# A change to a kernel

A Trainium2 kernel in raw Bass. Each change is traced through the code before it is run; then its result is given, and at the end why.

## The inputs

From the reference program:

~~~python
D_MODEL = 2048
BATCH = 1
SEQ = 256
DEPTH = 1
DEC_BATCH = 8
DEC_SEQ = 4
PAST_LEN = 2048
PAGE_SIZE = 128
RW_HEAD = 64
RW_WIDTH = D_MODEL // 2
RW_HEADS = RW_WIDTH // RW_HEAD
RW_DECAY_RANK = 64
RW_ICLR_RANK = 64
RW_COLS = 3 * RW_WIDTH + RW_DECAY_RANK + RW_ICLR_RANK
RW_SPLITS = (RW_WIDTH, 2 * RW_WIDTH, 3 * RW_WIDTH, 3 * RW_WIDTH + RW_DECAY_RANK)
GN_EPS = 64e-5
ML_HEADS = 4
ML_V_WIDTH = D_MODEL // 2
ML_QK_WIDTH = ML_V_WIDTH // 2
ML_DV = ML_V_WIDTH // ML_HEADS
ML_DQK = ML_QK_WIDTH // ML_HEADS
ML_CHUNK = 64
ML_COLS = 2 * ML_QK_WIDTH + 2 * ML_V_WIDTH + 2 * ML_HEADS
ML_SPLITS = (ML_QK_WIDTH, 2 * ML_QK_WIDTH, 2 * ML_QK_WIDTH + ML_V_WIDTH,
             2 * ML_QK_WIDTH + 2 * ML_V_WIDTH, 2 * ML_QK_WIDTH + 2 * ML_V_WIDTH + ML_HEADS)
POOL_WIDTH = D_MODEL // 2
POOL_WINDOWS = (2, 4, 8, 16)
POOL_GROUPS = len(POOL_WINDOWS)
POOL_GW = POOL_WIDTH // POOL_GROUPS
POOL_BUF = max(POOL_WINDOWS) - 1
N_BRANCH = 3
GATE_COLS = N_BRANCH * D_MODEL
~~~

The reference program's inputs, by name, type and shape:

~~~text
x_prompt: float32 [1, 256, 2048]
x_sample: float32 [8, 4, 2048]
cache_mem_k: float32 [1, 8, 256, 4, 128]
cache_mem_v: float32 [1, 8, 256, 4, 128]
state_rwkv_s: float32 [1, 8, 16, 64, 64]
state_rwkv_shift: float32 [1, 8, 3200]
state_mlstm_c: float32 [1, 8, 4, 128, 256]
state_mlstm_n: float32 [1, 8, 4, 128]
state_mlstm_m: float32 [1, 8, 4]
state_pool: float32 [1, 8, 15, 1024]
mem_prompt: float32 [1, 256, 2048]
g_mix: float32 [1, 2048]
w_in: float32 [1, 2048, 13448]
rw_mu: float32 [1, 3200]
rw_w0: float32 [1, 1024]
rw_w2: float32 [1, 64, 1024]
rw_a0: float32 [1, 1024]
rw_a2: float32 [1, 64, 1024]
rw_k_k: float32 [1, 1024]
rw_k_a: float32 [1, 1024]
rw_r_k: float32 [1, 1024]
rw_gn_w: float32 [1, 1024]
rw_gn_b: float32 [1, 1024]
ml_b_i: float32 [1, 4]
ml_b_f: float32 [1, 4]
ml_gn_w: float32 [1, 1024]
pool_w: float32 [1, 4, 256, 256]
pool_scale: float32 [1, 1024]
w_up_rwkv: float32 [1, 1024, 2048]
w_up_mlstm: float32 [1, 1024, 2048]
w_up_pool: float32 [1, 1024, 2048]
w_out: float32 [1, 2048, 2048]
g_xa: float32 [1, 2048]
g_mem: float32 [1, 2048]
xa_wq: float32 [1, 2048, 512]
xa_wk: float32 [1, 2048, 512]
xa_wv: float32 [1, 2048, 512]
xa_wo: float32 [1, 512, 2048]
g_moe: float32 [1, 2048]
moe_wr1: float32 [1, 2048, 4]
moe_br1: float32 [1, 4]
moe_wr2: float32 [1, 2048, 32]
moe_br2: float32 [1, 32]
moe_wg: float32 [1, 32, 2048, 256]
moe_wu: float32 [1, 32, 2048, 256]
moe_wd: float32 [1, 32, 256, 2048]
g_final: float32 [2048]
~~~

## The kernel

This version passes the check below. Parts that the changes do not touch are left out, as marked.

~~~python
from contextlib import ExitStack
import numpy as np
import concourse.bass as bass
from concourse import mybir
F32 = mybir.dt.float32
F32R = mybir.dt.float32r
ALU = mybir.AluOpType
ACT = mybir.ActivationFunctionType
AX = mybir.AxisListType
P = 128
D = 2048
KD = D // P
# ... lines 13 to 18 left out
RWT = 25
XW = 1 + NPR + NB * (1 + NL)
# ... lines 21 to 27 left out
WORK = 11680
FRONT = 11504
GATE_SLOT, UP_SLOT, OUT_SLOT = (1, 0), (2, 3), (1, 2, 0)
NE = 32
# ... lines 32 to 35 left out
def constants():
# ... lines 37 to 39 left out
    c["ident"] = (s == t)
    c["lt_le"] = np.concatenate([s < t, s <= t], 1)
# ... lines 42 to 44 left out
    c["ones"] = np.ones((P, P))
# ... lines 46 to 58 left out
    c["slot_id"] = np.tile(np.arange(NE), (P, 1))
    c["expert_id"] = np.tile(np.arange(NE), (P, 1))
    at, o = {}, 0
    for n, a in c.items():
        at[n] = (o, o + a.shape[1])
        o += a.shape[1]
    return np.concatenate([a.astype(np.float32) for a in c.values()], 1), at
CONST, CONST_AT = constants()
# ... lines 67 to 73 left out
class Steps:
    def __init__(self, ctx, nc, name, steps):
        self.sem = ctx.enter_context(nc.semaphore(name))
        self.steps = list(steps)
        assert len(set(self.steps)) == len(self.steps)
        self.place = {s: n + 1 for n, s in enumerate(self.steps)}
        self.n = len(self.steps)
        self.next = 0
        self.lap = 0
    def at(self, step, i=0):
        return (i + self.lap) * self.n + self.place[step]
    def done(self, ins, step):
        assert self.steps[self.next % self.n] == step, (step, self.steps[self.next % self.n])
        self.next += 1
        ins.then_inc(self.sem, 1)
    def left_out(self, eng, step, i, count=1):
        assert self.steps[self.next % self.n] == step
        eng.wait_ge(self.sem, self.at(step, i) - 1)
        self.next += count
        eng.sem_inc(self.sem, count)
NPAST = RWT * NB + KH * NB * BUF
def program(nc, A, O):
    with ExitStack() as ctx:
        at = {}
        def sb(name, shape, c=ctx):
            at[name] = -(-nc.sbuf_base // 32) * 32
            return c.enter_context(nc.sbuf_tensor(name, shape, F32))
        def rounded(name, shape, over, words=0):
            return nc.alloc_sbuf_tensor_at(name, shape, F32R, offset=at[over] + 4 * words)
        def placed(name, shape, over, words=0):
            return nc.alloc_sbuf_tensor_at(name, shape, F32, offset=at[over] + 4 * words)
        def sem(name, c=ctx):
            return c.enter_context(nc.semaphore(name))
# ... lines 107 to 111 left out
        ps = ctx.enter_context(nc.psum_tensor("ps", [P, 8, 512], F32))
        def K(name, rows=P, a=0, b=None, base=0):
            lo, hi = CONST_AT[name]
            return const[base:base + rows, lo + a:(hi if b is None else lo + b)]
# ... lines 116 to 126 left out
        with ExitStack() as mix:
            rwx = sb("rwx", [P, RWT, XW], mix)
# ... lines 129 to 131 left out
            x_h, x_l = rounded("x_high", [P, KD, T], "xn"), rounded("x_rest", [P, KD, T], "mrg")
            x_new = rounded("x_rest_late", [P, KD, T], "o_ml")
# ... lines 134 to 137 left out
            work = sb("work", [P, WORK], mix)
# ... lines 139 to 145 left out
def stage_front(nc, ctx0, A, O, env):
    ring, xn, mrg, ps, const, param, K, par, rwx, o_ml, o_pool, rounded, placed = (
        env[k] for k in "ring xn mrg ps const param K par rwx o_ml o_pool rounded placed".split())
    with ExitStack() as ctx:
        sem = lambda n: ctx.enter_context(nc.semaphore(n))
# ... lines 151 to 153 left out
        raw, w_rest = placed("w_raw", [P, SLOTS, KD, P], "ring"), rounded("w_rest", [P, SLOTS, KD, P], "ring")
        high = rounded("w_high", [P, 2, KD, P], "ring", 6144)
# ... lines 156 to 203 left out
        for h in H:
# ... lines 205 to 209 left out
            act_steps += [f"wp{h}", f"e{h}", f"c{h}", f"abs{h}"] + of_last("sq") + [f"cp{h}"] + ["sig"] * (h == 1) + of_last("root") + at_end("sq", "root")
            pool_steps += [f"add{h}{i}" for i in range(h + 1)] + [f"mean{h}", f"first{h}", f"d{h}"]
        q = Steps(ctx, nc, "f_pe", pe_steps)
        v = Steps(ctx, nc, "f_dve", dve_steps + ["o3"])
        a = Steps(ctx, nc, "f_act", act_steps)
        g_ = Steps(ctx, nc, "f_pool", pool_steps + ["pout", "ktm0", "ktm1", "gain", "y0", "o0", "ktm2", "y1", "o1", "ktm3", "y2", "o2", "y3"])
        def bank(t):
            return t if t < POOL_TILES else (2, 6)[t % 2]
        def tiles_at(h, place):
            first = O0 + 8 * h + sum(PLACES[:place])
            return range(first, first + PLACES[place])
        def outputs(t):
# ... lines 222 to 226 left out
            if t == LORA or t >= RW0:
                to = rwx[:, RWT - 1 if t == LORA else t - RW0, :]
# ... lines 229 to 296 left out
        def _(pe):
            mm, ident = nc.tensor.matmul, K("ident")
# ... lines 299 to 327 left out
            def turn_values(e):
# ... lines 329 to 331 left out
                for c in range(3):
                    n = P if c < 2 else NSM
                    b = (0, 1, 3, 4, 5, 7)[3 * e + c]
                    for j in range(4):
                        ins = nc.tensor.transpose(ps[0:n, b, j * P:(j + 1) * P], mlu[:, 8 + 4 * e + j, c * P:c * P + n], ident)
                    q.done(ins, f"vt{c}{e}")
            def scores(h):
# ... lines 339 to 349 left out
                sel = const[0:4, CONST_AT["head_row"][0] + h * P:CONST_AT["head_row"][0] + (h + 1) * P]
                mm(ps[:, 1, 0:T], sel, M, start=True, stop=True)
                mm(ps[:, 3, 0:T], sel, emt, start=True, stop=True)
                q.done(mm(ps[:, 3, T:T + NSM], sel, wprev[:, NPR:T], start=True, stop=True), f"b{h}")
                for c in range(3):
                    n = P if c < 2 else NSM
                    ins = nc.tensor.transpose(ps[0:n, 7, c * P:(c + 1) * P], kh[:, c * P:c * P + n], ident)
                q.done(ins, f"k{h}")
            def numerators(h):
# ... lines 359 to 366 left out
                one = K("ones")
                mm(ps[:, 1, 0:NPR], one, w0, start=True, stop=False)
                mm(ps[:, 1, P:NPR], one, w1, start=False, stop=False)
                mm(ps[:, 1, NPR:T], K("ones", NSM), wsm, start=False, stop=False)
# ... lines 371 to 378 left out
                for e in range(2):
                    ins = mm(ps[:, 4 + e, NPR:T], cq[:, e * P:(e + 1) * P], K("ident", NSM)[:, 0:NSM], start=False, stop=True)
                q.done(ins, f"n{h}")
            def prompt_state(h):
                pe.wait_ge(v.sem, v.at(f"k{h}"))
                for o, r0, r1 in ((ps[:, 7, 0:DV], vt[:, 0, h * DV:(h + 1) * DV], vt[:, 1, h * DV:(h + 1) * DV]),
                                  (ps[:, 7, DV:DV + 1], K("ones")[:, 0:1], K("ones")[:, 0:1])):
# ... lines 386 to 410 left out
            for t in range(O0):
# ... lines 412 to 414 left out
                if t == SUM_AFTER:
                    pe.wait_ge(constants_in, 16)
                    pe.wait_ge(squares, 2)
                    mm(ps[:, 7, 0:T], K("ones"), rstd[:, :], start=True, stop=True).then_inc(summed, 1)
                if t == GIF + 3:
                    pe.wait_ge(evac, GIF + 1)
                    q.done(mm(ps[0:4, 0, 0:T], const[0:8, CONST_AT["ident"][0] + 4:CONST_AT["ident"][0] + 8], gif[:, :],
                              start=True, stop=True), "fg")
                if t == GIF + 9:
                    pe.wait_ge(a.sem, a.at("ws"))
                    for c in range(3):
                        n = P if c < 2 else NSM
                        for i, r in enumerate((g, ws)):
                            ins = nc.tensor.transpose(ps[0:n, 7, c * 8 + 4 * i:c * 8 + 4 * i + 4], r[:, c * P:c * P + n],
                                                      K("ident", 4, 0, 4))
# ... lines 430 to 451 left out
        def _(act):
# ... lines 453 to 486 left out
            def root_of(h):
                act.wait_ge(v.sem, v.at(f"v{h}"))
                a.done(fn(mean[h][:, :], mean[h][:, :], ACT.Sqrt), f"root{h}")
# ... lines 490 to 557 left out
            fn(sout[:, :, :], rwx[:, :, NPR:XW:5], ACT.Copy).then_inc(shifted, 1)
        @block.vector
        def _(dve):
# ... lines 561 to 614 left out
            def weights(h):
# ... lines 616 to 626 left out
                for c in range(2):
                    tt(wts[:, c * NPR:c * NPR + P], wts[:, c * NPR:c * NPR + P], K("lt_le")[:, P:2 * P], ALU.mult)
# ... lines 629 to 664 left out
            def inverse_of(h):
                dve.wait_ge(a.sem, a.at(f"root{h}"))
# ... lines 667 to 720 left out
        def _(pool):
            tt, ts = nc.gpsimd.tensor_tensor, nc.gpsimd.tensor_scalar
            nc.gpsimd.memset(rwx[:, :, 0:1], 0.0)
            nc.gpsimd.memset(poolx[:, :, 0:BUF], 0.0)
            pool.wait_ge(past, 16)
            nc.gpsimd.tensor_copy(rwx[:, :, XW - 5 * NB:XW:5], past_in[:, 0:RWT * NB].rearrange("p (t b) -> p t b", b=NB))
# ... lines 727 to 796 left out
def stage_rwkv(nc, ctx0, A, O, env):
    ring, xn, mrg, ps, const, param, K, par, rwx, o_ml, o_pool, rounded, placed = (
        env[k] for k in "ring xn mrg ps const param K par rwx o_ml o_pool rounded placed".split())
    with ExitStack() as ctx:
        sem = lambda n: ctx.enter_context(nc.semaphore(n))
        sb = lambda n, s: ctx.enter_context(nc.sbuf_tensor(n, s, F32))
# ... lines 803 to 822 left out
        lora, rstd = rwx[:, RWT - 1, 0:T], env["rstd"]
        whole = ring[:, :, :].rearrange("p s n -> p (s n)")
        raw, w_up = (whole[:, lo:hi].rearrange("p (u k n) -> p u k n", u=2, n=P) for lo, hi in ((0, 4096), (6144, 8192)))
        w_rest, high = rounded("r_rest", [P, 2, KD, P], "ring"), rounded("r_high", [P, KD, P], "ring", 4096)
        x_h, x_old, x_new = env["x_h"], env["x_l"], env["x_new"]
        x_l, x_le = rounded("rx_low", [P, KD - 1, T], "ring", 8192), rounded("rx_low_end", [P, T], "x_low_end")
# ... lines 829 to 852 left out
        pe_steps += ["g0", "gs", "sa0", "sas", "y0", "ys", "s0", "g1", "H11", "sa1", "y1", "s1", "ds", "G11", "mean", "bonus", "var"]
        q = Steps(ctx, nc, "w_pe", pe_steps)
# ... lines 855 to 868 left out
        v = Steps(ctx, nc, "w_dve", dve_steps)
        act_steps = ["h00", "kksq", "tz", "ta", "root", "h01", "ek", "er", "ekap", "ec", "G00", "G01", "tr0", "tr1", "tr2", "h10"]
# ... lines 871 to 874 left out
        act_steps += ["g0", "gs", "sa0", "sas", "g1", "sa1", "ys", "G11", "sq", "groot"]
        a = Steps(ctx, nc, "w_act", act_steps)
# ... lines 877 to 879 left out
        g_ = Steps(ctx, nc, "w_pool", pool_steps + ["nx", "m1"])
# ... lines 881 to 942 left out
        def _(pe):
            mm, ident = nc.tensor.matmul, K("ident")
            pe.sem_inc(q.sem, q.n)
            with pe.Fori(0, N) as i:
# ... lines 947 to 994 left out
                for c in range(3):
# ... lines 996 to 998 left out
                    for j, src in enumerate((v_, kb[:, 0, :], kb[:, 1, :])):
                        ins = nc.tensor.transpose(ps[0:n, (5, 6, 2)[c], j * P:(j + 1) * P], src[:, c * P:c * P + n], ident)
# ... lines 1001 to 1028 left out
                for l in LV:
# ... lines 1030 to 1033 left out
                    for j in range(4):
                        ins = mm(ps[:, 6, j * P:(j + 1) * P], xm[:, l % 2, j, :], ident if l == 0 else tm[:, j, :],
                                 start=True, stop=True)
                    q.done(ins, f"z{l}")
                    if l == 0:
# ... lines 1039 to 1041 left out
                        for h in H:
                            ins = mm(ps[0:NSM, 4, h * NSM:(h + 1) * NSM], sxm[:, 0, h, :], K("ident", NSM)[:, 0:NSM], start=True, stop=True)
# ... lines 1044 to 1079 left out
                q.done(ins, "g0")
                for h in H:
                    o = ps[0:NSM, 4, P + 64 * h:P + 64 * h + 64]
                    mm(o, sk[:, h, 0, 0, :], vt(2, h, NSM), start=True, stop=False)
                    ins = mm(o, K("ident", NSM)[:, 0:NSM], s0t[0:NSM, h, :], start=False, stop=True)
# ... lines 1085 to 1104 left out
                for h in H:
                    o = ps[hs(h), 3, NPR:T]
                    ins = mm(o, s0t[NSM:64, h, :], const[NSM:64, CONST_AT["ident"][0] + NSM:CONST_AT["ident"][0] + 64],
# ... lines 1108 to 1120 left out
                q.done(ins, "g1")
                filler("G11", 18, 32)
                pe.wait_ge(a.sem, a.at("g1", i))
# ... lines 1124 to 1153 left out
        def _(act):
# ... lines 1155 to 1161 left out
            with act.Fori(0, N) as i:
# ... lines 1163 to 1183 left out
                a.done(fn(ek, ek, ACT.Sqrt), "root")
# ... lines 1185 to 1211 left out
                a.done(fn(rhs[:, 0, :], ps[:, 4, 0:P], ACT.Copy), "g0")
# ... lines 1213 to 1218 left out
                act.wait_ge(q.sem, q.at("g1", i))
                fn(rhs[:, 1, 0:64], ps[:, 4, 0:64], ACT.Copy)
                a.done(fn(rhs[:, 1, 64:128], ps[:, 5, 0:64], ACT.Copy), "g1")
# ... lines 1222 to 1236 left out
        def _(dve):
# ... lines 1238 to 1250 left out
            tt(dx[:, 0:XW - 1], rwx[:, 24, 0:XW - 1], rwx[:, 24, 1:XW], ALU.subtract).then_inc(dxd, 1)
            dve.wait_ge(dxd, 1)
            mix_prompt(rwx[:, 24, :], lora, par("mu", 24)).then_inc(mixed, 1)
            dve.wait_ge(mixed, 1)
            mix_samples(rwx[:, 24, :], lora, par("mu", 24)).then_inc(mixed, 1)
            dve.wait_ge(mixed, 2)
            for n, (out, row) in enumerate(((k, 8), (r, 0))):
                tt(dx[:, 0:XW - 1], rwx[:, row, 0:XW - 1], rwx[:, row, 1:XW], ALU.subtract).then_inc(dxd, 1)
                dve.wait_ge(dxd, 2 + 2 * n)
                mix(rwx[:, row, :], out, par("mu", row)).then_inc(dxd, 1)
# ... lines 1261 to 1263 left out
            with dve.Fori(0, N) as i:
# ... lines 1265 to 1275 left out
                def scaled(name):
# ... lines 1277 to 1280 left out
                x = rwx[:, bass.ds(i + 16, 1), :].rearrange("p o x -> p (o x)")
# ... lines 1282 to 1302 left out
                WA("root")
# ... lines 1304 to 1329 left out
                scaled("00")
                merge(0, 0)
                scaled("01")
                merge(0, 1)
                for x in H:
                    for h in H:
                        WQ(f"bk{x}{h}")
                        out = (kkm, bbm)[x][:, h, :, :, :].rearrange("p c x t -> p c (x t)")
                        v.done(tt(out, ps[:, 3 + 2 * x + h, :].rearrange("p (c n) -> p c n", c=2),
                                  K("lt_le").unsqueeze(1).to_broadcast([P, 2, 256]), ALU.mult), f"bk{x}{h}")
# ... lines 1340 to 1354 left out
                for l in LV:
                    if l == 0:
                        one4 = K("ident").unsqueeze(1).to_broadcast([P, 4, P])
                        one2 = K("ident", NSM)[:, 0:NSM].unsqueeze(1).to_broadcast([NSM, 2, NSM])
# ... lines 1359 to 1376 left out
                    if l == 2:
                        scaled("10")
                        for n, out, off in (("k", k, 9), ("r", r, 1)):
                            x = rwx[:, bass.ds(i + off, 1), :].rearrange("p o x -> p (o x)")
# ... lines 1381 to 1404 left out
                scaled("11")
# ... lines 1406 to 1417 left out
                v.done(stt(out=rwx[:, bass.ds(i, 1), 0:T].rearrange("p o t -> p (o t)"), in0=ekap, scalar=par("gn_b", i),
# ... lines 1419 to 1460 left out
def cross_places(env):
    placed, rounded = env["placed"], env["rounded"]
    vc0 = placed("vc0", [P, NB, XH, P], "work", 4096)
    vc1 = placed("vc1", [P, NB, XH, P], "ring", OUT_SLOT[11 % 3] * SLOT)
    return dict(kc=[placed("kc0", [P, 2, NB, MEM], "ring", 3 * SLOT), placed("kc1", [P, 2, NB, MEM], "o_ml")], vc=[vc0, vc1],
                mkt=placed("mkt", [P, XH, MEM], "rwx"), mv=placed("mv", [P, 2, XH * P], "rwx", XH * MEM),
                qt=placed("qt", [P, XH, NPR], "work", 9600), qs=placed("qs", [P, XH * 256 + 32], "work", 10624), high=rounded("gw_high", [P, 2, KD, P], "work"), rest=rounded("gw_rest", [P, 4, SLOT], "ring"))
ROWS = (P, P, NSM)
AHEAD_ROWS = 5
def expert_places(env):
    placed, rounded = env["placed"], env["rounded"]
    half = {n: placed(f"half_{n}", [P, SLOT], over, words) for n, over, words in (
        ("a", "ring", 0), ("b", "ring", 3 * SLOT), ("c", "rwx", 0), ("d", "work", SLOT), ("e", "ring", SLOT), ("f", "ring", 2 * SLOT))}
    return dict(
        halves=[(half["a"], half["b"]), (half["c"], half["d"]), (half["e"], half["f"])],
        wr=placed("wr", [P, KD, 36], "rwx", 4688), br=placed("br", [P, 36], "rwx", 5264), x2t=placed("x2t", [P, 3, D], "rwx", 5896),
        extra=placed("half_g", [P, SLOT], "mrg", T), y=placed("y_row", [P, AHEAD_ROWS, T], "mrg"), acc=placed("x_acc", [P, 3 * P], "work", 8192),
        square=placed("x_square", [P, 3 * P], "work", 8576))
# ... lines 1479 to 1483 left out
def stage_merge(nc, ctx0, A, O, env):
    ring, xn, mrg, ps, const, K, par, rwx, rounded, placed = (
        env[k] for k in "ring xn mrg ps const K par rwx rounded placed".split())
# ... lines 1487 to 1491 left out
    with ExitStack() as ctx:
        sem = lambda n: ctx.enter_context(nc.semaphore(n))
        gate, up = placed("gate", [P, 2, T], "work", 4096), placed("up", [P, 2, T], "work", 4672)
        x_h, x_l, rstd = env["x_h"], env["x_new"], env["rstd"]
        r_h = rounded("gr_high", [P, KH, T], "work", 5248)
        r_l = rounded("gr_rest", [P, KH, XW], "rwx")[:, :, 0:T]
        m_h, m_l = rounded("gm_high", [P, KD, T], "rwx", KH * XW), rounded("gm_rest", [P, KD, T], "mrg")
        half_h = rounded("gu_high", [P, 2, KH, P], "work", 7552)
        rest = places["rest"]
        mem = placed("mem", [P, KD, MEM], "ring", 3 * SLOT)
        mem_h, mem_l = rounded("mem_high", [P, KD, MEM], "o_ml"), rounded("mem_rest", [P, KD, MEM], "work", 4096)
        vt = placed("vT", [P, XH, MEM], "work", 8192)
        xq_h, xq_l = rounded("xq_high", [P, KD, T], "mrg"), rounded("xq_rest", [P, KD, T], "rwx", KH * XW)
        acc_m, acc_r = placed("acc_m", [P, MEM], "work", 10624), placed("acc_r", [P, T], "rwx", KH * XW + KD * T)
        square = placed("square", [P, T], "work", 10880)
# ... lines 1507 to 1510 left out
        q = Steps(ctx, nc, "g_pe", [f"{x}{d}" for d in range(4) for x in "GU"])
        a = Steps(ctx, nc, "g_act", [f"G{d}" for d in range(4)])
        v = Steps(ctx, nc, "g_dve", [f"{x}{d}" for d in range(4) for x in "sum"])
# ... lines 1514 to 1584 left out
        def _(pe):
            mm, ident = nc.tensor.matmul, K("ident")
# ... lines 1587 to 1611 left out
            for j in range(TILES):
# ... lines 1613 to 1623 left out
                if j == SUM_AFTER:
                    pe.wait_ge(summed_m, 2 * KD - 1)
                    mm(ps[:, 0, 0:MEM], K("ones"), acc_m[:, :], start=True, stop=True).then_inc(norm_sums, 1)
                if j == KD + 1:
                    pe.wait_ge(summed_r, 2 * KD - 1)
                    mm(ps[:, 1, 0:T], K("ones"), acc_r[:, :], start=True, stop=True).then_inc(norm_sums, 1)
                if j == KD + 2 * XH:
                    evacuated(pe, KD + 2 * XH - 1)
                    for m in range(2):
                        for h in range(XH):
                            ins = nc.tensor.transpose(ps[:, 2 + m, h * P:(h + 1) * P], vt[:, h, m * P:(m + 1) * P], ident)
                        ins.then_inc(turned, 1)
        @block.scalar
        def _(act):
# ... lines 1638 to 1668 left out
            for k in range(KH):
                copy(r_h[:, k, :], rwx[:, k, 0:T]).then_inc(rh, 1)
# ... lines 1671 to 1707 left out
        def _(dve):
# ... lines 1709 to 1736 left out
            for k in range(KH):
                dve.wait_ge(rh, k + 1)
                tt(r_l[:, k, :], rwx[:, k, 0:T], r_h[:, k, :], ALU.subtract).then_inc(rl, 1)
# ... lines 1740 to 1744 left out
            def variance(n, bank, acc, width):
                dve.wait_ge(norm_sums, n)
                nc.vector.tensor_scalar(acc[:, :], ps[:, bank, 0:width], 1.0 / D, RMS_EPS, ALU.mult, ALU.add).then_inc(mean, 1)
            def root_inverse(n, acc):
                dve.wait_ge(rooted, n)
                nc.vector.reciprocal(acc[:, :], acc[:, :]).then_inc(inverse, 1)
# ... lines 1751 to 1788 left out
        def _(pool):
            tt = nc.gpsimd.tensor_tensor
            def add_square(acc, x, k, done):
                if k == 0:
                    tt(acc, x, x, ALU.mult).then_inc(done, 1)
                    return
                pool.wait_ge(done, 2 * k - 1)
                sq = square[:, 0:acc.shape[1]]
                tt(sq, x, x, ALU.mult).then_inc(done, 1)
                pool.wait_ge(done, 2 * k)
                tt(acc, acc, sq, ALU.add).then_inc(done, 1)
# ... lines 1800 to 1814 left out
def stage_cross(nc, ctx0, A, O, env):
    ring, res, ps, const, K, rounded, placed = (env[k] for k in "ring xn ps const K rounded placed".split())
    kc, vc, mkt, mv, qt, qs, high = (env["cross"][k] for k in "kc vc mkt mv qt qs high".split())
    caches = env["caches"]
    wr, br, x2t, y, acc, square = (env["late"][k] for k in "wr br x2t y acc square".split())
    par = env["par"]
    with ExitStack() as ctx:
        pr = placed("pr", [P, 3, MEM], "mrg")
        seen, pt = placed("seen", [P, P], "mrg", 768), placed("pt", [P, 2, 2, P], "mrg", 1024)
        psq = placed("psq", [P, 2, XH, 288], "rwx", KH * XW)
        ot_h, ot_l = rounded("ot_high", [P, XH, T], "mrg", 1536), rounded("ot_rest", [P, XH, T], "mrg", 2688)
# ... lines 1826 to 1830 left out
        cleared, squared = ctx.enter_context(nc.semaphore("x_cleared")), ctx.enter_context(nc.semaphore("x_squared"))
# ... lines 1832 to 1835 left out
        pe_steps = ["s0", "s1"] + sum([ahead("s", j) + [f"t{j}"] + ([f"o{j - 1}"] if j else []) + (["seen"] if j == 6 else []) for j in J], []) + ["o8"]
        q = Steps(ctx, nc, "x_pe", pe_steps + sum([[f"w{j}"] + ([f"x{j - 1}"] if j else []) for j in range(KD)], []))
        a = Steps(ctx, nc, "x_act", ["e0"] + sum([([f"e{j + 1}"] if j < 8 else []) + [f"t{j}"]
                                                  + (["seen"] if j == 5 else [f"o{j - 1}"] if j else []) + (["o4"] if j == 6 else []) for j in J], [])
                  + ["o8"] + sum([[f"y{j}"] + ([f"h{2 + j // 4}"] if j in (3, 7) else []) + ([f"z{j // 4 - 1}"] if j in (4, 8, 12) else [])
                                  for j in range(KD - 1)], []))
        v = Steps(ctx, nc, "x_dve", ["mx0", "nb0", "mx1", "nb1"] + sum([[f"r{j}", f"p{j}"] + ahead("mx", j) + ahead("nb", j)
                                                                        + ([f"o{j - 1}"] if j and j != 5 else []) + (["o4"] if j == 6 else []) for j in J], [])
                  + ["o8"] + sum([[f"w{j}"] + ([f"l{2 + j // 5}"] if j in (4, 8) else []) for j in range(KD)], []))
# ... lines 1845 to 1866 left out
        def _(pool):
            nc.gpsimd.memset(psq[:, :, :, :], 0.0).then_inc(cleared, 1)
            nc.gpsimd.memset(acc[:, T:3 * P], 0.0)
            nc.gpsimd.memset(square[:, T:3 * P], 0.0)
            pool.wait_ge(q.sem, q.at("o4"))
            nc.gpsimd.memset(x2t[:, 2, :], 0.0).then_inc(cleared, 1)
            for k in range(KD - 1):
                pool.wait_ge(v.sem, v.at(f"w{k}"))
                if k == 0:
                    nc.gpsimd.tensor_tensor(acc[:, 0:T], res[:, k, :], res[:, k, :], ALU.mult).then_inc(squared, 1)
                    continue
                pool.wait_ge(squared, 2 * k - 1)
                nc.gpsimd.tensor_tensor(square[:, 0:T], res[:, k, :], res[:, k, :], ALU.mult).then_inc(squared, 1)
                pool.wait_ge(squared, 2 * k)
                nc.gpsimd.tensor_tensor(acc[:, 0:T], acc[:, 0:T], square[:, 0:T], ALU.add).then_inc(squared, 1)
        @block.tensor
        def _(pe):
            mm, ident = nc.tensor.matmul, K("ident")
# ... lines 1885 to 1920 left out
            for j in J:
# ... lines 1922 to 1926 left out
                for m in range(2):
                    ins = nc.tensor.transpose(ps[:, 2 + j % 2, m * P:(m + 1) * P], pr[:, j % 3, m * P:(m + 1) * P], ident)
# ... lines 1929 to 1931 left out
                if j == 6:
                    pe.wait_ge(a.sem, a.at("seen"))
                    q.done(nc.tensor.transpose(ps[:, 4, P:2 * P], seen[:, :], ident), "seen")
# ... lines 1935 to 1937 left out
            def by_token(j):
                pe.wait_ge(a.sem, a.at(f"y{j}"))
                for c, n in enumerate(ROWS):
# ... lines 1941 to 1943 left out
                for c, n in enumerate(ROWS):
                    ins = nc.tensor.transpose(ps[0:n, 5 + c, (j % 4) * P:(j % 4 + 1) * P], y[:, j % AHEAD_ROWS, c * P:c * P + n], ident)
# ... lines 1946 to 1962 left out
        def _(act):
# ... lines 1964 to 2003 left out
            for j in range(KD - 1):
# ... lines 2005 to 2010 left out
                if j in (4, 8, 12):
                    act.wait_ge(q.sem, q.at(f"x{j - 1}"))
                    for c, n in enumerate(ROWS):
# ... lines 2014 to 2027 left out
            def rest_of(n):
                dve.wait_ge(a.sem, a.at(f"h{n}"))
                v.done(tt(block_of(rest, n), block_of(ring, n), high_of(n), ALU.subtract), f"l{n}")
            for j in range(AHEAD):
                maxima(j)
            for j in J:
                dve.wait_ge(a.sem, a.at(f"e{j}"))
                v.done(nc.vector.reciprocal(sm[:, j:j + 1], sm[:, j:j + 1]), f"r{j}")
                dve.wait_ge(v.sem, v.at(f"r{j}"))
                v.done(nc.vector.tensor_scalar(pr[:, j % 3, :], pr[:, j % 3, :], sm[:, j:j + 1], None, ALU.mult), f"p{j}")
                if j + AHEAD < 9:
                    maxima(j + AHEAD)
                if j >= 1 and j != 5:
                    results(j - 1)
                if j == 6:
                    results(4)
            results(8)
            for j in range(KD):
                dve.wait_ge(q.sem, q.at(f"w{j}"))
                v.done(tt(res[:, j, :], res[:, j, :], ps[:, j % 4, 0:T], ALU.add), f"w{j}")
                if j in (4, 8):
                    rest_of(2 + j // 5)
def stage_moe(nc, ctx0, A, O, env):
    ring, res, ps, const, K, par, placed, rounded = (env[k] for k in "ring xn ps const K par placed rounded".split())
    halves, wr, br, x2t, y, acc, square = (env["late"][k] for k in "halves wr br x2t y acc square".split())
# ... lines 2053 to 2063 stand in the diff
        takeT, sg, h = placed("takeT", [P, T], "work", 2816), placed("sg", [P, HID], "work", 3104), placed("h", [P, HID], "work", 3360)
        hT = placed("hT", [P, NF, P], "work", 3616)
        comb, pos = placed("comb", [P, C, ROUNDS * NE], "work", 9600), placed("pos", [P, C, ROUNDS * NE], "work", 10464)
        putT = rounded("putT", [P, T], "work", 11328)
        sq, inv = placed("f_sq", [P, 8, T], "work", 8192), placed("f_inv", [P, T], "work", 10496)
        fin = [placed("fin0", [P, 12, T], "ring"), placed("fin1", [P, 4, T], "ring", 3 * SLOT)]
        ex, pen, gsum = sb("ex", [P, C, 4]), sb("pen", [P, C, 4]), sb("gsum", [P, C, 1])
        top, first = sb("top", [P, C, 2]), sb("first", [P, C, 2])
        gates, rstd = sb("gates", [P, C, 2]), sb("e_rstd", [P, C])
        count, over = sb("count", [P, 1]), sb("over", [P, ROUNDS - 1])
        turns_f, turns = sb("turns_f", [P, 1]), sb("turns", [P, 1], mybir.dt.int32)
        slot_gate = sb("slot_gate", [P, 1])
        y_h, y_l = (rounded(n, [P, D], "mrg", w) for n, w in (("y_h", 0), ("y_l", D)))
        slot, extra = env["expert_slots"], env["late"]["extra"]
        first_in = [sem(f"e_first{n}") for n in range(3)]
        first_gu, first_d = (extra, halves[0][1]), (halves[0][0], halves[1][1], halves[1][0], halves[2][1])
        stored, chosen, squared = sem("e_stored"), sem("e_chosen"), sem("e_squared")
# ... lines 2081 to 2088 stand in the diff
                     "later", "count", "over", "osum", "turns"])
        vr = Steps(ctx, nc, "e_dve0", router)
        pe_steps = ["t", "u0"] + [f"s{k}" for k in range(KH)] + ["u1"] + [f"s{k}" for k in range(KH, KD)]
        q = Steps(ctx, nc, "e_pe", pe_steps + ["u2", "x0", "u3", "x1", "x2", "h", "x3"] + [f"d{n}" for n in range(4)])
        a = Steps(ctx, nc, "e_act", ["t", "x0", "g", "x1", "x2", "h", "x3"] + [f"y{n}" for n in range(4)])
        v = Steps(ctx, nc, "e_dve", ["sel"] + [f"s{k}" for k in range(KD)] + ["m", "h", "put", "y"])
        for s_ in (q, a, v):
            s_.lap = 1
        block = ctx.enter_context(nc.Block())
        def last_turn(eng):
            eng.wait_ge(vr.sem, vr.at("turns"))
            return eng.value_load(turns[0:1, 0:1], min_val=QUADS - 1, max_val=QUADS * ROUNDS - 1)
        def fin_row(k):
            return fin[0][:, k, :] if k < 12 else fin[1][:, k - 12, :]
        @block.sync
        def _(sp):
            def group(n, j):
                for u in range(2):
                    load_half(sp, A, env, n, j, u)
            group(2, 0)
            sp.wait_ge(qr.sem, qr.at("x"))
            load_half(sp, A, env, 3, 0, 0, extra, first_in[0])
            def first_rest():
                sp.wait_ge(q.sem, q.at("u0", 0))
                load_half(sp, A, env, 3, 0, 1)
# ... lines 2114 to 2119 left out
                load_half(sp, A, env, 2, 1, 0)
                for free, n, u in (("u3", 0, 1), ("d0", 0, 0), ("d1", 1, 1), ("d2", 1, 0), ("d3", 2, 1)):
                    sp.wait_ge(q.sem, q.at(free, 0))
                    load_half(sp, A, env, n, 1, u)
            def rest_of_turn(i):
                for n in range(3, 6):
                    sp.wait_ge(q.sem, q.at(f"u{n - 3}", i))
                    group(n, i % QUADS)
            def first_of_next(i):
                for n, free in enumerate(("u3", "d1", "d3")):
                    sp.wait_ge(q.sem, q.at(free, i))
                    group(n, (i + 1) % QUADS)
            first_rest()
            end = last_turn(sp)
            with sp.Fori(1, end) as i:
                rest_of_turn(i)
                first_of_next(i)
            rest_of_turn(end)
            for n, done in ((12, 4), (0, 5), (4, 6), (8, 7)):
                sp.wait_ge(f_done, done)
                src = fin[0][:, n:n + 4, :] if n < 12 else fin[1][:, :, :]
                sp.dma_start(O["y"][:, n:n + 4, :], src).then_inc(stored, 16)
            sp.wait_ge(stored, 64)
        @block.tensor
        def _(pe):
# ... lines 2145 to 2150 stand in the diff
                ins = mm(ps[0:n, 4, 36 * c:36 * c + 36], y[:, j % AHEAD_ROWS, c * P:c * P + n], wr[:, j, :], start=False, stop=(c == 0))
            qr.done(ins, "r")
# ... lines 2153 to 2173 stand in the diff
                o = ps[:, BANKS[k % len(BANKS)], 0:T]
                mm(o, y_h[:, k * P:(k + 1) * P], putT[:, :], start=True, stop=False)
                q.done(mm(o, y_l[:, k * P:(k + 1) * P], putT[:, :], start=False, stop=True), f"s{k}")
            def gather(g):
                for k in range(4 * g, 4 * g + 4):
                    for c in range(C):
                        ins = mm(ps[:, g % 2, (k % 4) * P:(k % 4 + 1) * P], x2t[:, c, k * P:(k + 1) * P],
                                 put[:, c, :], start=(c == 0), stop=(c == C - 1))
                return ins
            def turned():
                for c in range(C):
                    ins = nc.tensor.transpose(ps[:, 3, c * P:c * P + ROWS[c]], take[0:ROWS[c], c, :],
                                              K("ident", ROWS[c], 0, ROWS[c]))
                q.done(ins, "t")
            def experts(g, i):
                first = isinstance(i, int)
                if first and g == 3:
                    pe.wait_ge(first_in[0], 16)
                else:
                    pe.wait_ge(slot[g % 3][0], 16 if first else i * 32 + 16 * (g // 3))
                pe.wait_ge(slot[g % 3][1], i * 32 + 16 * (g // 3 + 1))
                w = [t.rearrange("p (u k f) -> p u k f", u=2, k=4) for t in (first_gu if first and g == 3 else halves[g % 3])]
                for k in range(4):
                    for u in range(4):
                        ins = mm(ps[u * CAP:(u + 1) * CAP, 2, :], xg[:, 4 * g + k, u * CAP:(u + 1) * CAP], w[u // 2][:, u % 2, k, :],
                                 start=(g == k == 0), stop=(g == k == 3))
                q.done(ins, f"u{g}")
            def hidden(i):
                pe.wait_ge(v.sem, v.at("h", i))
                pe.wait_ge(a.sem, a.at("t", i))
                for f in range(NF):
                    ins = nc.tensor.transpose(ps[:, 3, f * P:(f + 1) * P], h[:, f * P:(f + 1) * P], ident)
# ... lines 2206 to 2212 left out
                w = (first_d[n] if first else halves[1 + n // 2][n % 2]).rearrange("p (u f d) -> p u f d", u=4, f=NF)
                pe.wait_ge(v.sem, v.at(f"s{max(k for k in range(KD) if BANKS[k % len(BANKS)] == 4 + n)}", i))
                for f in range(NF):
                    for u in range(4):
                        ins = mm(ps[u * CAP:(u + 1) * CAP, 4 + n, :], hT[:, f, u * CAP:(u + 1) * CAP], w[:, u, f, :],
                                 start=(f == 0), stop=(f == NF - 1))
                q.done(ins, f"d{n}")
            def next_gather(g, i):
                if g >= 2:
                    pe.wait_ge(a.sem, a.at(f"x{g - 2}", i))
                else:
                    pe.wait_ge(v.sem, v.at(f"s{12 + g}", i))
                q.done(gather(g), f"x{g}")
            def end_of_turn(i):
                pe.wait_ge(v.sem, v.at("sel", i))
                next_gather(0, i)
                experts(3, i)
                next_gather(1, i)
                next_gather(2, i)
                hidden(i)
                next_gather(3, i)
                pe.wait_ge(a.sem, a.at("h", i))
                for n in range(4):
                    down(n, i)
            def first_turn():
# ... lines 2238 to 2243 stand in the diff
                experts(0, 0)
                q.left_out(pe, "s0", 0, KH)
                qr.done(gather(1), "g1")
                qr.done(gather(2), "g2")
                pe.wait_ge(ar.sem, ar.at("g1"))
                experts(1, 0)
                q.left_out(pe, f"s{KH}", 0, KD - KH)
                qr.done(gather(3), "g3")
                pe.wait_ge(ar.sem, ar.at("g2"))
                experts(2, 0)
                pe.wait_ge(ar.sem, ar.at("g3"))
                end_of_turn(0)
            def scatters(i):
                pe.wait_ge(a.sem, a.at("h", i - 1))
                turned()
                pe.wait_ge(a.sem, a.at("x0", i - 1))
                experts(0, i)
                pe.wait_ge(v.sem, v.at("y", i - 1))
                for k in range(KH):
                    scatter(k, i - 1)
                pe.wait_ge(a.sem, a.at("x1", i - 1))
                experts(1, i)
                for k in range(KH, KD):
                    scatter(k, i - 1)
                pe.wait_ge(a.sem, a.at("x2", i - 1))
                experts(2, i)
                pe.wait_ge(a.sem, a.at("x3", i - 1))
            def last_of_all(i):
# ... lines 2272 to 2285 left out
                def sums(ks):
                    for k in ks:
                        pe.wait_ge(f_square, k + 1)
                        mm(ps[:, 3, 0:T], ones, sq[:, k % 8, :], start=(k == 0), stop=(k == KD - 1)).then_inc(f_summed, 1)
                down(0, i)
                down(1, i)
                rows(1, range(8))
                down(2, i)
                sums(range(4))
                down(3, i)
                rows(2, range(8, 12))
                sums(range(4, 8))
                rows(3, range(12, 16))
                sums(range(8, 16))
            first_turn()
            end = last_turn(pe)
            with pe.Fori(1, end) as i:
                scatters(i)
                end_of_turn(i)
            last_of_all(end)
        @block.gpsimd
        def _(pool):
            for k in range(12):
                pool.wait_ge(last, k + 1)
                nc.gpsimd.tensor_scalar(fin_row(k), res[:, k, :], par("g_final", k), None, ALU.mult).then_inc(scaled, 1)
        @block.scalar
        def _(act):
            fn = nc.scalar.activation
# ... lines 2314 to 2319 stand in the diff
            act.wait_ge(vr.sem, vr.at("inv"))
            for c, n in enumerate(ROWS):
                ins = fn(x2t[0:n, c, 1536:2048], ps[0:n, 5 + c, :], ACT.Copy, scale=rstd[0:n, c:c + 1])
            ar.done(ins, "z")
            for c, n in enumerate(ROWS):
                ins = fn(x2t[0:n, c, 0:1536], x2t[0:n, c, 0:1536], ACT.Copy, scale=rstd[0:n, c:c + 1])
            ar.done(ins, "scaled")
            act.wait_ge(vr.sem, vr.at("gdiff"))
            ar.done(fn(ex[:, :, :], ex[:, :, :], ACT.Exp), "ex")
            act.wait_ge(vr.sem, vr.at("dv"))
            ar.done(fn(gates[:, :, 1:2], gates[:, :, 1:2], ACT.Exp), "e2")
            def place(g):
                return fn(xg[:, 4 * g:4 * g + 4, :].rearrange("p k s -> p (k s)"), ps[:, g % 2, :], ACT.Copy)
            def first_place(g):
                act.wait_ge(qr.sem, qr.at(f"g{g}"))
                ar.done(place(g), f"g{g}")
            def turned(i):
                act.wait_ge(q.sem, q.at("t", i))
                act.wait_ge(v.sem, v.at("y", i - 1))
                a.done(fn(takeT[:, :], ps[:, 3, 0:T], ACT.Copy, accum_out=slot_gate[:, :]), "t")
            def rest_of_turn(i, last_one=False):
                def placed(g):
                    if last_one:
                        a.left_out(act, f"x{g}", i)
                        return
                    act.wait_ge(q.sem, q.at(f"x{g}", i))
                    a.done(place(g), f"x{g}")
# ... lines 2347 to 2379 left out
            fn(inv[:, :], inv[:, :], ACT.Sqrt).then_inc(f_root, 1)
        @block.vector
        def _(dve):
            tt, ts, stt = nc.vector.tensor_tensor, nc.vector.tensor_scalar, nc.vector.scalar_tensor_tensor
            red = nc.vector.tensor_reduce
            dve.sem_inc(v.sem, v.n)
            def then(ins, step):
                vr.done(ins, step)
                dve.wait_ge(vr.sem, vr.at(step))
            slots = lambda t: t[:, :, :].rearrange("p c (u s) -> p c u s", u=4)
            number_of = K("slot_id", P, 0, CAP).unsqueeze(1).unsqueeze(1).to_broadcast([P, C, 4, CAP])
            def of_turn(t, i):
                return t[:, :, bass.ds(i * 4, 4)].unsqueeze(3).to_broadcast([P, C, 4, CAP])
            def puts(i):
                for c in range(C):
                    ins = tt(slots(put)[:, c], number_of[:, c], of_turn(pos, i)[:, c], ALU.is_equal).then_inc(chosen, 1)
                return ins
            def takes(i):
                for c in range(C):
                    dve.wait_ge(chosen, i * C + C)
                    ins = tt(slots(take)[:, c], slots(put)[:, c], of_turn(comb, i)[:, c], ALU.mult)
                return ins
            tt(square[:, 0:T], res[:, KD - 1, :], res[:, KD - 1, :], ALU.mult).then_inc(squared, 1)
            then(nc.vector.memset(L[:, :, :], 0.0), "zero")
            dve.wait_ge(qr.sem, qr.at("sum"))
# ... lines 2405 to 2410 stand in the diff
            then(ins, "le0")
            wide = lambda t, n: t.to_broadcast([P, C, n])
            number = K("expert_id").unsqueeze(1)
            lg = L[:, :, 0:4]
            then(red(top[:, :, 0:1], lg, AX.X, ALU.max), "gmax")
            then(tt(ex[:, :, :], lg, wide(top[:, :, 0:1], 4), ALU.subtract), "gdiff")
            then(tt(pen[:, :, :], lg, wide(top[:, :, 0:1], 4), ALU.is_ge), "geq")
            then(stt(out=pen[:, :, :], in0=pen[:, :, :], scalar=-1000.0, in1=number[:, :, 0:4].to_broadcast([P, C, 4]),
                     op0=ALU.mult, op1=ALU.add), "gidx")
            then(red(first[:, :, 0:1], pen[:, :, :], AX.X, ALU.min), "gfirst")
            then(tt(pen[:, :, :], pen[:, :, :], wide(first[:, :, 0:1], 4), ALU.is_equal), "gone")
            then(ts(pen[:, :, :], pen[:, :, :], 1e30, -1e30, ALU.mult, ALU.add), "pen")
            by_group = lambda t: t.rearrange("p c (g e) -> p c g e", g=4)
            for c in range(C):
                ins = tt(by_group(L[:, :, 4:36])[:, c], by_group(L[:, :, 4:36])[:, c],
                         pen[:, c, :].unsqueeze(2).to_broadcast([P, 4, 8]), ALU.add)
            then(ins, "le")
            le = L[:, :, 4:36]
            for n in range(2):
                then(red(top[:, :, n:n + 1], le, AX.X, ALU.max), f"top{n}")
                then(tt(score[:, :, :], le, wide(top[:, :, n:n + 1], NE), ALU.is_ge), f"eq{n}")
                then(stt(out=score[:, :, :], in0=score[:, :, :], scalar=-1000.0, in1=number.to_broadcast([P, C, NE]),
                         op0=ALU.mult, op1=ALU.add), f"idx{n}")
                then(red(first[:, :, n:n + 1], score[:, :, :], AX.X, ALU.min), f"first{n}")
                then(tt(pick[n][:, :, :], score[:, :, :], wide(first[:, :, n:n + 1], NE), ALU.is_equal), f"one{n}")
                if n == 0:
                    then(stt(out=le, in0=pick[0][:, :, :], scalar=-2e30, in1=le, op0=ALU.mult, op1=ALU.add), "le2")
            then(tt(sel[:, :, :], pick[0][:, :, :], pick[1][:, :, :], ALU.add), "sel")
            then(tt(gates[:, :, 1:2], top[:, :, 1:2], top[:, :, 0:1], ALU.subtract), "dv")
            dve.wait_ge(qr.sem, qr.at("rank"))
            then(stt(out=rank[:, :, :], in0=ps[:, 0, 0:C * NE].rearrange("p (c e) -> p c e", c=C), scalar=1.0, in1=sel[:, :, :],
                     op0=ALU.add, op1=ALU.mult), "pos0")
            round_ = lambda t, r: t[:, :, r * NE:(r + 1) * NE]
            at_round = lambda r: ts(round_(pos, r), rank[:, :, :], float(-1 - r * CAP), None, ALU.add)
            then(at_round(0), "pos")
            puts(0)
            dve.wait_ge(ar.sem, ar.at("ex"))
            then(red(gsum[:, :, :], ex[:, :, :], AX.X, ALU.add), "gsum")
            then(nc.vector.reciprocal(gsum[:, :, :], gsum[:, :, :]), "pg")
            dve.wait_ge(ar.sem, ar.at("e2"))
            then(ts(gates[:, :, 0:1], gates[:, :, 1:2], 1.0, None, ALU.add), "e2p")
            then(nc.vector.reciprocal(gates[:, :, 0:1], gates[:, :, 0:1]), "g1")
            then(tt(gates[:, :, 0:1], gates[:, :, 0:1], gsum[:, :, :], ALU.mult), "g1p")
            then(tt(gates[:, :, 1:2], gates[:, :, 1:2], gates[:, :, 0:1], ALU.mult), "g2")
            tt(pick[0][:, :, :], pick[0][:, :, :], wide(gates[:, :, 0:1], NE), ALU.mult)
            then(tt(pick[1][:, :, :], pick[1][:, :, :], wide(gates[:, :, 1:2], NE), ALU.mult), "c0")
# ... lines 2457 to 2462 left out
            dve.wait_ge(qr.sem, qr.at("count"))
            then(red(count[:, :], ps[:, 4, 0:NE], AX.X, ALU.max), "count")
            for r in range(1, ROUNDS):
                ins = ts(over[:, r - 1:r], count[:, :], float(r * CAP), float(QUADS), ALU.is_gt, ALU.mult)
# ... lines 2467 to 2469 left out
            def selected(i):
                dve.wait_ge(q.sem, q.at("t", i))
                puts(i + 1)
                v.done(takes(i + 1), "sel")
# ... lines 2474 to 2493 left out
            dve.wait_ge(qr.sem, qr.at("g3"))
# ... lines 2495 to 2504 left out
            v.left_out(dve, "sel", end)
# ... lines 2506 to 2520 left out
            for n in range(0, 12, 4):
                dve.wait_ge(scaled, n + 4)
# ... lines 2523 to 2533 left out
def lay_out(i):
# ... lines 2535 to 2565 left out
    gu = np.concatenate([g["moe_wg"][0], g["moe_wu"][0]], 2).reshape(NE // 4, 4, 4, 4, P, 4 * P)
    a["w_egu"] = gu.transpose(0, 2, 4, 1, 3, 5).reshape(NE // 4, 4, P, 2 * SLOT)
    ed = g["moe_wd"][0].reshape(NE // 4, 4, 2, P, 2, 2, HALF // 2)
    a["w_ed"] = ed.transpose(0, 4, 3, 5, 1, 2, 6).reshape(NE // 4, 2, P, 2 * SLOT)
# ... lines 2570 to 2604 left out
~~~

## The check

Each version is built for the chip and then run in the instruction-level simulator with its race detector on. The run must end, and the outputs must be finite and agree with the reference within bounds. A version can fail by a data race, a semaphore race, a deadlock, NaN or inf, wrong values, a read of memory that it has not written, or a refusal by the build. The simulator fills memory that was never written with NaN and refuses most reads of bytes that still belong to an earlier tile.

## Change 1, to the kernel above

~~~diff
--- before.py
+++ after.py
@@ -2053,11 +2053,13 @@
     C, CAP, ROUNDS, QUADS = 3, 32, -(-T // 32), NE // 4
     HID, NF = 2 * P, 2
     BANKS = (0, 1, 6, 7, 4, 5)
+    KEEP_BUSY = 9
     with ExitStack() as ctx:
         sem = lambda n: ctx.enter_context(nc.semaphore(n))
         sb = lambda n, s, t=F32: ctx.enter_context(nc.sbuf_tensor(n, s, t))
         L = placed("L", [P, C, 36], "rwx", 5304)
-        score, sel, rank = (placed(n, [P, C, NE], "rwx", w) for n, w in (("score", 5416), ("sel", 5512), ("rank", 5608)))
+        score, rank = placed("score", [P, C, NE], "rwx", 5416), placed("rank", [P, C, NE], "rwx", 5608)
+        sel, counting = rounded("sel", [P, C, NE], "rwx", 5512), rounded("counting", [P, 2, P], "work", 8960)
         pick = [placed(f"pick{n}", [P, C, NE], "rwx", 5704 + 96 * n) for n in range(2)]
         xg = placed("xg", [P, KD, P], "work")
         put, take = placed("put", [P, C, P], "work", 2048), placed("take", [P, C, P], "work", 2432)
@@ -2081,8 +2083,8 @@
         y_low, scattered, last, f_square, f_summed, scaled = (
             sem(f"e_{n}") for n in ("ylow", "scattered", "last", "fsq", "fsum", "fgain"))
         f_mean, f_root, f_inv, f_done = (sem(f"e_{n}") for n in ("fmean", "froot", "finv", "fdone"))
-        qr = Steps(ctx, nc, "e_pe0", ["r", "x", "sum", "rank", "count"] + [f"g{g}" for g in range(4)])
-        ar = Steps(ctx, nc, "e_act0", ["y", "root", "z", "scaled", "ex", "e2"] + [f"g{g}" for g in range(4)])
+        qr = Steps(ctx, nc, "e_pe0", ["sum", "r", "x", "rank", "g0", "count", "g1", "g2", "g3"])
+        ar = Steps(ctx, nc, "e_act0", ["y", "counting", "root", "z", "scaled", "ex", "e2"] + [f"g{g}" for g in range(4)])
         router = (["zero", "var", "inv", "le0", "gmax", "gdiff", "geq", "gidx", "gfirst", "gone", "pen", "le"]
                   + sum([[f"top{n}", f"eq{n}", f"idx{n}", f"first{n}", f"one{n}"] + (["le2"] if n == 0 else []) for n in range(2)], [])
                   + ["sel", "dv", "pos0", "pos", "gsum", "pg", "e2p", "g1", "g1p", "g2", "c0", "comb", "take",
@@ -2145,6 +2147,12 @@
             mm, ident = nc.tensor.matmul, K("ident")
             pe.sem_inc(q.sem, q.n)
             j = KD - 1
+            pe.wait_ge(squared, 1)
+            ones = K("ones")
+            for c in range(C):
+                mm(ps[:, 3, c:c + 1], acc[:, c * P:(c + 1) * P], ones[:, 0:1], start=True, stop=False)
+                ins = mm(ps[:, 3, c:c + 1], square[:, c * P:(c + 1) * P], ones[:, 0:1], start=False, stop=True)
+            qr.done(ins, "sum")
             pe.wait_ge(ar.sem, ar.at("y"))
             for c in reversed(range(C)):
                 n = ROWS[c]
@@ -2153,21 +2161,15 @@
             for c, n in enumerate(ROWS):
                 ins = nc.tensor.transpose(ps[0:n, 5 + c, (j % 4) * P:(j % 4 + 1) * P], y[:, j % AHEAD_ROWS, c * P:c * P + n], ident)
             qr.done(ins, "x")
-            pe.wait_ge(squared, 1)
-            earlier, ones = K("lt_le", b=P), K("ones")
-            for c in range(C):
-                mm(ps[:, 3, c:c + 1], acc[:, c * P:(c + 1) * P], ones[:, 0:1], start=True, stop=False)
-                ins = mm(ps[:, 3, c:c + 1], square[:, c * P:(c + 1) * P], ones[:, 0:1], start=False, stop=True)
-            qr.done(ins, "sum")
+            for n in range(KEEP_BUSY):
+                mm(ps[:, 2, 0:256], ident, K("lt_le"), start=True, stop=True)
+            pe.wait_ge(ar.sem, ar.at("counting"))
             pe.wait_ge(vr.sem, vr.at("sel"))
             for c in range(C):
                 for e in range(c + 1):
-                    left = (earlier if e == c else ones)[0:ROWS[e], :]
+                    left = counting[0:ROWS[e], 0 if e == c else 1, :]
                     ins = mm(ps[:, 0, c * NE:(c + 1) * NE], left, sel[0:ROWS[e], e, :], start=(e == 0), stop=(e == c))
             qr.done(ins, "rank")
-            for e in range(C):
-                ins = mm(ps[:, 4, 0:NE], ones[0:ROWS[e], :], sel[0:ROWS[e], e, :], start=(e == 0), stop=(e == C - 1))
-            qr.done(ins, "count")
             def scatter(k, i):
                 if k >= len(BANKS):
                     pe.wait_ge(v.sem, v.at(f"s{k - len(BANKS)}", i + 1))
@@ -2238,6 +2240,9 @@
                 pe.wait_ge(chosen, C)
                 pe.wait_ge(ar.sem, ar.at("scaled"))
                 qr.done(gather(0), "g0")
+                for e in range(C):
+                    ins = mm(ps[:, 4, 0:NE], counting[0:ROWS[e], 1, :], sel[0:ROWS[e], e, :], start=(e == 0), stop=(e == C - 1))
+                qr.done(ins, "count")
                 pe.wait_ge(vr.sem, vr.at("take"))
                 turned()
                 pe.wait_ge(ar.sem, ar.at("g0"))
@@ -2314,6 +2319,8 @@
             act.sem_inc(a.sem, a.n)
             j = KD - 1
             ar.done(fn(y[:, j % AHEAD_ROWS, :], res[:, j, :], ACT.Copy, scale=par("g_moe", j)), "y")
+            fn(counting[:, 0, :], K("lt_le", b=P), ACT.Copy)
+            ar.done(fn(counting[:, 1, :], K("ones"), ACT.Copy), "counting")
             act.wait_ge(vr.sem, vr.at("var"))
             ar.done(fn(rstd[:, :], rstd[:, :], ACT.Sqrt), "root")
             act.wait_ge(qr.sem, qr.at("x"))
@@ -2405,6 +2412,7 @@
             then(ts(rstd[:, :], ps[:, 3, 0:C], 1.0 / D, RMS_EPS, ALU.mult, ALU.add), "var")
             dve.wait_ge(ar.sem, ar.at("root"))
             then(nc.vector.reciprocal(rstd[:, :], rstd[:, :]), "inv")
+            dve.wait_ge(qr.sem, qr.at("r"))
             for c, n in enumerate(ROWS):
                 ins = stt(out=L[0:n, c, :], in0=ps[0:n, 4, 36 * c:36 * c + 36], scalar=rstd[0:n, c:c + 1], in1=br[0:n, :],
                           op0=ALU.mult, op1=ALU.add)
~~~

### Trace

1. The diff, in order.
- Constants: KEEP_BUSY = 9. `sel` becomes F32R at the same place, rwx 5512. New F32R `counting` [P, 2, P] at work 8960.
- Steps: `qr` is now sum, r, x, rank, g0, count, g1, g2, g3; `ar` gains "counting" in second place.
- PE: the "sum" matmuls (bank 3) move ahead of "r" (bank 4) and "x" (banks 5 to 7).
- PE: nine filler matmuls go to bank 2, then a wait for "counting". "rank" (bank 0) takes `counting` as stationary operand, and "count" (bank 4) leaves this point.
- PE: "count" comes after `gather(0)`, with `counting[.., 1, :]`.
- ACT: two Copies write `counting`.
- DVE: a wait for qr "r" stands before the `L` reads of bank 4.

2. Does `counting` overlap live bytes? It takes 2·128 = 256 words, work 8960 to 9216. `acc` holds 8192 to 8576 and `square` 8576 to 8960, so the "sum" matmuls, which read `square` up to word 384, stop at 8960 exactly. `w_egu` gives 2·SLOT = 4·4·512 = 8192, so SLOT is 4096 and `half_d` ends at 8192. With ROUNDS = ceil(288/32) = 9, `comb` takes 864 words from 9600 and `pos` follows at 10464. `xg`, `put`, `take`, `sg`, `h` and `hT` end by 3872. The one overlap is `sq`, 8192 + 8·288 = 10496. Its final squares feed `sums`, called from `last_of_all(end)` after all turns. Their writer lines are left out, but the results they square exist only after scatters that PE issues long after "count". Closed.

3. Who wrote `counting` before the first read? ACT, with both Copies, and the second increments "counting". PE has `pe.wait_ge(ar.sem, ar.at("counting"))`, value 2, before "rank". The increment sits on the second Copy; ScalarE is a strict FIFO queue, so it covers the first Copy as well. `K("lt_le", b=P)` is columns 0 to 127, the strict `s < t` half, the same table as the removed `earlier`. "ones" is [P, 128]. Slice 0 serves e == c and slice 1 serves e < c, as before.

4. Is F32R legal for these operands? Both matmul operands are F32R: `sel` is written by a DVE `tensor_tensor` under that F32R name, and `counting` by ACT under its own. The scatter already pairs `y_h` with an F32R `putT`. The contraction rows are 128, 128 and 32; the outputs are 32 columns of F32 in PSUM, starting at partition 0. `sel` also enters "pos0" as in1 of a `scalar_tensor_tensor` beside F32 operands. VectorE computes in fp32, and `tt(r_l[...], rwx[...], r_h[...])` mixes the two types as well, though in another instruction. All values are 0 or 1, so rounding loses nothing, and sums up to 288 are exact in fp32. A builder restriction on F32R shape is not stated in the Trainium skill; no printed line breaks one.

5. Counts on `ar`. ACT performs y (1), counting (2), root (3), z (4), scaled (5), then ex, e2 and g0 to g3, matching the list and its assertion. Every waiter uses `ar.at`, so no literal goes stale.

6. Counts on `qr`. PE performs sum (1), r (2), x (3), rank (4), g0 (5), count (6), g1, g2, g3. That agrees with the list; `turned()` and `experts` between them use `q`. SP waits for "x", now 3, before loading `extra` at mrg 288 upward. The y row of j = 15 is 15 % 5 = 0, words 0 to 287, outside the load, and older rows were read before.

7. Which orders did the old position of "sum" supply? DVE waited for "sum", third on PE, so "r" was covered. Now "sum" is first and covers neither. DVE reads `ps[.., 4, 36 * c..]` for "le0"; the new `dve.wait_ge(qr.sem, qr.at("r"))` waits for 2. That also keeps the bank 4 reads behind the bank 4 writes. ACT reads banks 5 to 7 for "z" after `act.wait_ge(qr.sem, qr.at("x"))`. "var" reads only bank 3 while PE may write bank 4 or 5 to 7. Closed.

8. Is bank 3 free when "sum" starts earlier? The cross stage's j = 15 used bank 15 % 4 = 3, read by a DVE add into res. PE now skips the wait for "y" but keeps `pe.wait_ge(squared, 1)`. That increment sits on a DVE multiply behind the add in VectorE's FIFO, and the multiply fills `square` from res. `acc` was finished by the pool in the earlier block; what orders the blocks is in unprinted lines, and this wait on `squared` was the only one guarding `acc` before too. ACT's `y` does not touch `acc`, and ACT passes no wait in this block before it. So the move removes no edge for `acc`.

9. Accumulation bits. The "r" matmuls use start=False, continuing a bank 4 group. The "sum" start flags clear bits in bank 3 only, since the clear covers one bank (the Trainium skill, PSUM page). Within bank 3 each column is finished before the next column's start clears. "x" and the fillers touch other banks. "count" starts a new group in bank 4 after "r" has stopped.

10. Fillers: nine writes of 256 columns in bank 2, moving `K("lt_le")` [P, 256], stationary `ident`, both F32 and initialised. The last earlier reader of bank 2 is the DVE add of w14, before the multiply that raised `squared`. Next comes `experts(0, 0)`, whose first matmul per 32-partition group has start=True (g == k == 0). PE completes its matmuls in order. Nothing reads the filler result, and no ACT or DVE line touches bank 2 before u3. Closed.

11. Moved "count". Bank 4 was last read by "le0"; PE has passed "sel" (later on vr), so that read is done. DVE reads `ps[:, 4, 0:NE]` after qr "count", now 6. The next writer is down(0, 0), behind `a.at("h", 0)` and "h" from DVE, whose code follows the count read. ACT reads bank 0 after g0 while PE writes bank 4: different banks. "rank" in bank 0 is read by "pos0", and `gather(0)` waits for `chosen` of C = 3, raised by puts issued after "pos0" was waited for. `sel` is now read later, until "count"; no printed line rewrites it, and lines 2457 to 2462 are left out.

12. Is there a cycle? DVE needs "count" only after "take". PE reaches "count" after g0, which needs `chosen` (puts precede "gsum") and "scaled". ACT's "scaled" needs "inv" and "x"; "inv" needs root, root needs var, var needs sum, and sum needs the first DVE multiply. PE waits for "take" only after issuing "count". DVE's new wait for "r" needs "y", ACT's first step. PE waits for "rank" inputs on "sel", which needs "le0", behind "r". No wait points backwards.

13. Names: `ones` is now bound before "r" and still serves `sums`. `earlier` has no remaining printed use. The filler's `n` is rebound by later loops and parameters; the "x" loop stands before it, and `j` is unchanged.

14. Weighing. The riskiest new access is the DVE read of bank 4 after "sum" stopped covering "r", closed by `dve.wait_ge(qr.sem, qr.at("r"))`. Second is `counting` in reused work memory, closed by word 8960 being the end of `square`. What remains uncertain is a builder rule on the F32R operands and the unprinted DVE lines. The forecast is that this version passes.

Verdict before the run: it passes the check (chance of passing: 88 in 100).

### Result

The version passed the check. It also gave the right result on a Trainium2 chip.

## Why change 1 passed

A near version failed with a data race:

~~~text
PsumBankConflict: PSUM bank conflict (core 0): DVE READ(ps) and the earlier PE WRITE(ps) both use PSUM bank 4, partitions 0-31, and nothing orders them: the earlier instruction is PE instruction #8960 and engine DVE is only synchronized with PE instructions through #8957.
Prior Instruction I-11051 :  PE Matmult out=[dt.float32@ps_set+2048:[[4096, 128], [1, 36]]] in=[dt.float32@wr_6256_set+540:[[576, 128], [1, 36]], dt.float32@y_row_6260_set:[[1440, 128], [1, 128]]] start_tensor_calc=False stop_tensor_calc=True tile_size=(128, 128) tile_position=(0, 0)  update:S[e_pe0]++1
[cut]
~~~

From that version to this one:

~~~diff
--- before.py
+++ after.py
@@ -2413,4 +2413,5 @@
             dve.wait_ge(ar.sem, ar.at("root"))
             then(nc.vector.reciprocal(rstd[:, :], rstd[:, :]), "inv")
+            dve.wait_ge(qr.sem, qr.at("r"))
             for c, n in enumerate(ROWS):
                 ins = stt(out=L[0:n, c, :], in0=ps[0:n, 4, 36 * c:36 * c + 36], scalar=rstd[0:n, c:c + 1], in1=br[0:n, :],
~~~

The weak place is DVE's read of `ps[0:n, 4, 36 * c:36 * c + 36]` for "le0". Before the change PE finished "r", "x" and "sum" in that order, so DVE's wait for "sum" also covered the bank 4 matmuls of "r". Now `qr` is "sum", "r", "x": reaching "sum" is value 1 and says nothing of "r". The added `dve.wait_ge(qr.sem, qr.at("r"))` waits for value 2, which the last "r" matmul raises.

The near version differs only by that line. Its message names a DVE read against a PE write in bank 4. The write is PE #8960, with 36 columns out and an `e_pe0` increment, and DVE was synchronized only through #8957. The gap of three fits the three "r" matmuls, so #8957 is likely the last "sum" matmul.

The deciding rule comes from the message: both accesses use one bank and nothing orders them. The PSUM page of the Trainium skill adds that a TensorE write meeting a VectorE read in one bank and quadrant raises `PSUM_COLLISION` on the chip. The near version on a chip: not run. "x" needs no such repair, since ACT waits for it before reading banks 5 to 7.

The trace in hindsight. The forecast was right. Step 7 decided it, tracing the lost cover of "r" and the line that restores it; the near version's message confirms that risk.

Step 8 is false in "this wait on `squared` was the only one guarding `acc` before too". That semaphore is raised by DVE's multiply into `square`; no printed line makes it follow the pool's last add into `acc`, which raises a different semaphore, `x_squared`. What orders `acc` across the stages is left out.

Step 2 is also too narrow in "The one overlap is `sq`": `vT` of the merge stage, placed at work 8192, covers the words of `counting` too. It belongs to an earlier stage, so it did not change the forecast.

Steps 2, 8, 10 and 11 leaned in part on left-out lines: the writer of `sq`, the join between stages, other users of bank 2, and lines that might rewrite `sel`. The pass settles the build's acceptance of the F32R operands and shows no race in those places in the simulator; the chip run adds a right result.

To carry over. When producer steps on one semaphore are reordered, check each consumer that waited only for a later step: a step moved to the front no longer covers the others, and each PSUM bank read that nothing else orders needs a wait that covers its own writer.
